# A change to a kernel

A Trainium2 kernel in raw Bass. Each change is traced through the code before it is run; then its result is given, and at the end why.

## The inputs

From the reference program:

~~~python
D_MODEL = 1024
BATCH = 1
SEQ = 1024
DEPTH = 1
H_R = 8
N_R = 64
C_R = H_R * N_R
DECAY_LORA = 64
AAA_LORA = 64
GATE_LORA = 128
RW_SIZES = (C_R, C_R, C_R, DECAY_LORA, AAA_LORA, GATE_LORA)
RW_COLS = sum(RW_SIZES)
LNX_EPS = 64e-5
H_M = 4
DK_M = 64
DV_M = 128
C_MQK = H_M * DK_M
C_MV = H_M * DV_M
ML_SIZES = (C_MQK, C_MQK, C_MV, C_MV, H_M, H_M)
ML_COLS = sum(ML_SIZES)
QK_CONV = 4
CHUNK = 64
GATE_CAP = 15.0
N_IN = RW_COLS + ML_COLS
D_MIX = C_R + C_MV
D_FF = 2816
FFN_CONV = 3
NORM_EPS = 1e-6
_first_inputs = first_inputs
_narrow_inputs = first_inputs
D_RNN = 1024
RNN_BLOCKS = 8
RNN_BLOCK_W = D_RNN // RNN_BLOCKS
CONV_W = 4
LRU_C = 8.0
N_HEADS = 8
QK_NOPE = 128
QK_ROPE = 64
QK_DIM = QK_NOPE + QK_ROPE
V_DIM = 128
Q_LORA = 256
KV_LORA = 256
ROPE_THETA = 10000.0
Q_BLOCK = 128
N_GROUPS = 8
EXPERTS_PER_GROUP = 8
N_EXPERTS = N_GROUPS * EXPERTS_PER_GROUP
TOP_K = 2
D_EXPERT = 256
MOE_BLOCK = 128
EPS = 1e-6
_drawn_inputs = setup_inputs
def setup_inputs(seed=0):
    out = dict(first_inputs(seed))
    for name, value in second_inputs(seed + 1).items():
        if name != "x":
            out[name + "_2"] = value
    return out
def setup_inputs(seed=0):
    import zlib
    import numpy as np
    out = dict(_drawn_inputs(seed))
    spreads = {}
    factors = {'conv_b_2': 7.234,
     'lru_ba_2': 64.0,
     'lru_bx_2': 64.0,
     'q_norm_g_2': 8.0,
     'kv_norm_g_2': 8.0,
     'qk_norm_q_g_2': 8.0,
     'qk_norm_k_g_2': 8.0,
     'router_bg_2': 64.0,
     'router_be_2': 64.0,
     'lru_wa_2': 4.461,
     'norm2_g_2': 4.715}
    for name, (base, spread) in spreads.items():
        noise = np.random.default_rng([zlib.crc32(name.encode()), seed]).standard_normal(out[name].shape)
        drawn = base * np.exp(spread * noise) if base else spread * noise
        out[name] = __import__('jax').numpy.asarray(drawn.astype(out[name].dtype))
    for name, factor in factors.items():
        out[name] = (out[name] * factor).astype(out[name].dtype)
    return out
~~~

## The kernel

This version passes the check below. Parts that the changes do not touch are left out, as marked.

~~~python
import math
from contextlib import ExitStack
import numpy as np
import concourse.bass as bass
from concourse import mybir
F32 = mybir.dt.float32
F32R = mybir.dt.float32r
I32 = mybir.dt.int32
U32 = mybir.dt.uint32
ALU = mybir.AluOpType
ACT = mybir.ActivationFunctionType
AX = mybir.AxisListType
P = 128
SEQ = 1024
HALF = 512
DM = 1024
DT = DM // P
ALIGN = 128
# ... lines 19 to 24 left out
    def sem(name):
        held.append(nc.alloc_semaphore(f"{prefix}_{name}"))
        return held[-1]
# ... lines 28 to 35 left out
def split_matmuls(pe, out, w_hi, w_lo, x_hi, x_lo, first, last, reopened=False):
# ... lines 37 to 39 left out
def keep_clock(pe, out, C, n, width=HALF):
# ... lines 41 to 48 left out
    at, table = 0, {}
# ... lines 50 to 54 left out
        table[name] = at
# ... lines 56 to 59 left out
    at, table = 0, {}
# ... lines 61 to 63 left out
        table[name] = at
        at += n
    return table, at
CONST, NCONST = _const_table()
# ... lines 68 to 104 left out
def lay_out(a):
# ... lines 106 to 108 left out
    L = {k: np.asarray(x)[0] for k, x in a.items() if k not in ("x", "norm_f_g", "positions_2")}
# ... lines 110 to 126 left out
    gates = np.concatenate([w_in[:, 3328:3332], z(28), w_in[:, 3332:3336], z(92)], 1)
# ... lines 128 to 139 left out
    router = np.concatenate([L["router_wg_2"], L["router_we_2"][:, turned_over]], 1)
    router = np.transpose(np.reshape(router, (8, P, 72)), (1, 0, 2)).reshape(P, 8 * 72)
    w13 = np.concatenate([L["exp_w1_2"], L["exp_w3_2"]], 2)
    w13 = np.ascontiguousarray(np.transpose(np.reshape(w13, (8, 8, 8, P, 512))[:, ::-1], (1, 0, 3, 2, 4))).reshape(64 * P, 4096)
    ew2 = np.ascontiguousarray(np.transpose(np.reshape(L["exp_w2_2"], (8, 8, 2, P, DM))[:, ::-1], (1, 0, 3, 2, 4))).reshape(64 * P, 2048)
# ... lines 145 to 157 left out
        self.eng, self.sem, self.n = eng, sem, 0
# ... lines 159 to 167 left out
def mlstm_stage(nc, proj, rows_src, dec_src, y_out, V, C):
# ... lines 169 to 174 left out
    with ExitStack() as ctx:
        sb = lambda n, s, d=F32: ctx.enter_context(nc.sbuf_tensor(f"ml_{n}", s, d, align_bytes=phase(s)))
        sem = stage_semaphores(nc, ctx, "ml")
# ... lines 178 to 188 left out
        den, den2, den_sq, v_sum, rms, inv = (sb(n, [P, DT]) for n in ("den", "den2", "den_sq", "v_sum", "rms", "inv"))
# ... lines 190 to 206 left out
        stored = [sem(f"stored{i}") for i in range(2)]
# ... lines 208 to 488 left out
CH = 64
NCH = SEQ // CH
def rwkv_scan_stage(nc, scr, masks, cat, first_w, early, have, V, C):
    NB, NL = SEQ // P, LEVELS - 1
    BUFS = 3
    BANK_T, BANK_X, BANK_Z, BANK_Y, BANK_S, BANK_M = 0, 2, 4, 5, 6, 7
    with ExitStack() as ctx:
        sb = lambda n, s, d=F32: ctx.enter_context(nc.sbuf_tensor(f"rs_{n}", s, d, align_bytes=phase(s)))
        sem = stage_semaphores(nc, ctx, "rs")
# ... lines 498 to 500 left out
        scale = sb("scale", [P, 4, NCH])
# ... lines 502 to 512 left out
        sq, rms, inv = (sb(n, [P, 4, 2, CH]) for n in ("sq", "rms", "inv"))
# ... lines 514 to 516 left out
        ahead = [(first_w[j], have["w_raw"][:, j, :], have["w_hi"][:, j, :], have["w_lo"][:, j, :]) for j in range(2)]
        ahead += [(cat[4 + k], c_raw[:, k, :], early[:, 0, k, :], early[:, 1, k, :]) for k in range(4)]
        ahead_loaded, ahead_hi, ahead_lo = [sem(f"ahead_loaded{i}") for i in range(len(ahead))], sem("ahead_hi"), sem("ahead_lo")
        ps = ctx.enter_context(nc.psum_tensor("rs_ps", [P, 8, 512], F32))
        loaded = [sem(f"loaded{i}") for i in range(BUFS)]
        kv_loaded = [sem(f"kv_loaded{i}") for i in range(BUFS)]
        stored = [sem("stored")]
# ... lines 524 to 540 left out
        half = lambda b, f: ps[:, b, f * 256:(f + 1) * 256].rearrange("p (m t) -> p m t", m=4)
# ... lines 542 to 914 left out
        def _(pool):
# ... lines 916 to 946 left out
            last = (NB - 1) % BUFS
# ... lines 948 to 961 left out
GROUPS = 3
SLOTS = 2 * GROUPS
# ... lines 964 to 969 left out
PAIRS = N_EXP // 2 + EXTRA + OVER_PAIRS
# ... lines 971 to 973 left out
def norm_dense_stage(nc, name, src, w, order, gain, eps_col, V, C, params, out, make_side, inner=None):
    KT, NH = DT, 2
    NT = len(order)
    vecs, consts, vecs_in, consts_in = params
    ones, ident = C[:, CONST["ones"]:CONST["ones"] + P], C[:, CONST["ident"]:CONST["ident"] + P]
    with ExitStack() as ctx:
        sb = lambda n, s, d=F32: ctx.enter_context(nc.sbuf_tensor(f"{name}_{n}", s, d, align_bytes=phase(s)))
        sem = stage_semaphores(nc, ctx, name)
# ... lines 982 to 997 left out
        rms, inv = sb("rms", [P, DT]), sb("inv", [P, DT])
# ... lines 999 to 1003 left out
        stored = [sem(f"stored{i}") for i in range(2)]
# ... lines 1005 to 1017 left out
        kept = [i for i in range(NT) if side.target(i) is None]
# ... lines 1019 to 1222 left out
def feed_stage(nc, cat, xT, w_out, w_up, w_down, x1, x2, gated, next_w, early, kept, V, C):
    KF, CHUNKS, READY, HK = 22, 3, 2, DT // 2
    K_ORDER = [4, 5, 6, 7, 0, 1, 2, 3]
    NP, RING = 7, 6
# ... lines 1227 to 1238 left out
    with ExitStack() as ctx:
        sb = lambda n, s, d=F32: ctx.enter_context(nc.sbuf_tensor(f"ff_{n}", s, d, align_bytes=phase(s)))
        sem = stage_semaphores(nc, ctx, "ff")
# ... lines 1242 to 1254 left out
        rms, inv = sb("rms", [P, DT]), sb("inv", [P, DT])
# ... lines 1256 to 1308 left out
        w_loaded, up_loaded, aux_loaded, x_loaded, stored, x1_stored, g_stored = (
            [sem(f"{n}{i}") for i in range(2)] for n in ("w_loaded", "up_loaded", "aux_loaded", "x_loaded", "stored", "x1_stored", "g_stored"))
# ... lines 1311 to 1328 left out
        def source(q):
            i, s = divmod(q, NP)
            ra, rb = up_raw[i % 2][:, 0, :], up_raw[i % 2][:, 1, :]
            of = sums_of if i else first_sums
# ... lines 1333 to 1951 left out
        def _(pool):
# ... lines 1953 to 1955 left out
            def combine(i, j):
                half = NP * (i - 1)
                ra, rb = up_raw[i % 2][:, 0, :], up_raw[i % 2][:, 1, :]
                of = sums_of if i else first_sums
# ... lines 1960 to 2063 left out
class RwkvSide(Side):
    def __init__(self, nc, lora, w_up_g, scr, proj, ml_rows, ml_dec, V, C, sb, sem, aux, ring, sq, sq_sum, acc_free):
        self.nc, self.lora, self.w_up_g, self.scr, self.V, self.C, self.aux, self.acc_free = nc, lora, w_up_g, scr, V, C, aux, acc_free
        self.proj, self.ml_rows, self.ml_dec = proj, ml_rows, ml_dec
        self.lora_w, self.upg_w = sb("lora_w", [P, 512]), sb("upg_w", [P, 512])
        self.pre, self.mine = sb("pre", [P, SEQ + 3]), sb("mine", [P, SEQ])
        self.wa, self.gl, self.kx, self.a_, self.g, self.reset = (sb(n, [P, SEQ]) for n in ("wa", "gl", "kx", "a", "g", "reset"))
# ... lines 2071 to 2092 left out
        self.v_stored, self.g_stored, self.kt_stored, self.last_stored = (sem(n) for n in ("v_stored", "g_stored", "kt_stored", "last_stored"))
# ... lines 2094 to 2112 left out
        self.o_buf, self.kept, self.stored = o_buf, kept, stored
# ... lines 2114 to 2136 left out
    def tensor(self, pe, i):
        nc, aux = self.nc, self.aux
        ones = self.C[:, CONST["head_ones"]:CONST["head_ones"] + P]
        half = lambda h: slice(h * HALF, (h + 1) * HALF)
# ... lines 2141 to 2248 left out
        nc, V = self.nc, self.V
# ... lines 2250 to 2303 left out
        nc, st, V, aux, acc_free = self.nc, self.st, self.V, self.aux, self.acc_free
# ... lines 2305 to 2414 left out
def second_projection_stage(nc, src, w, order, eps_col, V, C, out, inner_rows, have, lru_w, hg, positions, trig, kpe_at):
    KT, NT, NU, NS, CW = DT, len(order), (len(order) - 1) // 2, 3, 3 * P
# ... lines 2417 to 2427 left out
    with ExitStack() as ctx:
        sb = lambda n, s, d=F32: ctx.enter_context(nc.sbuf_tensor(f"in2_{n}", s, d, align_bytes=phase(s)))
        sem = stage_semaphores(nc, ctx, "in2")
# ... lines 2431 to 2441 left out
        rms, inv, inv_f, inv_sq, mean_2 = (sb(n, [P, DT]) for n in ("rms", "inv", "inv_f", "inv_sq", "mean_2"))
# ... lines 2443 to 2455 left out
        sp_, m8, m16, p8 = sb("sp", [P, 4, DT]), sb("m8", [P, DT]), sb("m16", [P, DT]), sb("p8", [P, DT])
# ... lines 2457 to 2460 left out
        stored, hg_stored, gate_w_loaded = ([sem(f"{n}{i}") for i in range(2)] for n in ("stored", "hg_stored", "gate_w"))
# ... lines 2462 to 2469 left out
        s_ready, q_hi, q_lo, used, p1_kept, taken, tile_done, last_ready, last_done = (
# ... lines 2471 to 3066 left out
def latent_attention_stage(nc, proj, latents, w_q, w_kv, trig, out, first_w, hg, ahead, places, V, C):
# ... lines 3068 to 3074 left out
    with ExitStack() as ctx:
        sb = lambda n, s, d=F32: ctx.enter_context(nc.sbuf_tensor(f"at_{n}", s, d, align_bytes=phase(s)))
        over = lambda n, place, s, d=F32: nc.alloc_sbuf_tensor_at(f"at_{n}", s, d, offset=place)
        sem = stage_semaphores(nc, ctx, "at")
# ... lines 3079 to 3116 left out
        stored = [sem(f"stored{i}") for i in range(2)]
# ... lines 3118 to 3328 left out
        def _(act):
# ... lines 3330 to 3336 left out
            def high_latent(k):
                act.wait_ge(x_loaded[k], 16)
                nc.scalar.activation(x_hi[:, k, :], x_raw[:, k, :], ACT.Copy, scale=V[:, gains[k]:gains[k] + 1]).then_inc(x_hi_done, 1)
            def square_latent(k):
                nc.scalar.activation(x_sq[:, k, :], x_raw[:, k, :], ACT.Square).then_inc(x_squared, 1)
            def take_query(g, f):
# ... lines 3343 to 3348 left out
                nc.scalar.activation(q_g[:, g % 2, fs(f)], q_bank(g, f), ACT.Copy, scale=col("qg_n")).then_inc(q_evicted, 1)
            def take_key(g, f):
# ... lines 3351 to 3356 left out
                nc.scalar.activation(k_g[:, g % 2, fs(f)], k_bank(g, f), ACT.Copy, scale=col("kg_n")).then_inc(k_evicted, 1)
# ... lines 3358 to 3365 left out
            def evict_values(j):
                i, t = divmod(j, NQ)
                act.wait_ge(v_made, j + 1)
                nc.scalar.activation(v_tok[:, 4 * i:4 * i + 4, t * P:(t + 1) * P], v_bank(j).rearrange("p (h d) -> p h d", h=4), ACT.Copy,
                                     scale=kv_inv[:, t:t + 1]).then_inc(v_copied, 1)
# ... lines 3371 to 3375 left out
            def rates(g):
                act.wait_ge(logs_ready, 2 * g + 2)
                nc.scalar.activation(k_sq[:, :], k_sq[:, :], ACT.Exp, scale=-0.5).then_inc(roots_ready, 1)
                if g:
                    act.wait_ge(scales_ready, g)
                nc.scalar.activation(q_inv[:, :], q_root[:, :], ACT.Exp, scale=-0.5).then_inc(roots_ready, 1)
            def probs(h, b):
# ... lines 3383 to 3387 left out
                nc.scalar.activation(pr[:, u, 0:w], score[:, u, 0:w], ACT.Exp, bias=bias[:, n:n + 1],
                                     scale=q_scale[:, h % 2, b:b + 1], accum_out=total[:, n:n + 1]).then_inc(prob_ready, 1)
# ... lines 3390 to 3416 left out
            nc.scalar.activation(kv_rms[:, :], ob[:, 0:NQ], ACT.Sqrt, bias=eps, scale=1.0 / LAT).then_inc(kv_rms_ready, 1)
# ... lines 3418 to 3462 left out
        def _(pe):
            last = [lambda: None]
# ... lines 3465 to 3494 left out
            def value(j):
                i, t = divmod(j, NQ)
                if i == 0:
                    if j >= 2:
                        pe.wait_ge(v_copied, j - 1)
                    if j == NQ - 1:
                        last[0] = lambda: pe.wait_ge(v_copied, NQ)
# ... lines 3502 to 3639 left out
                if b == 7 and g + 1 < H:
                    key(g + 1, 1)
                if (h, b, 1) in late_v:
                    value(late_v[h, b, 1])
# ... lines 3644 to 3650 stand in the diff
        sb = lambda n, s, d=F32: ctx.enter_context(nc.sbuf_tensor(f"mr_{n}", s, d, align_bytes=phase(s)))
        sem = stage_semaphores(nc, ctx, "mr")
        tiles = lambda t: t[:, :].rearrange("p (k c) -> p k c", c=SEQ)
        w_raw, w_front, _, a_hi = ahead
        a_lo, b_hi, b_lo = (nc.alloc_sbuf_tensor_at(f"mr_{n}", [P, KT, SEQ], F32R, offset=at[n]) for n in ("a_lo", "b_hi", "b_lo"))
        x = tiles(wide["b_hi"])
# ... lines 3657 to 3675 left out
        def scratch(*shape):
            n = math.prod(shape)
            flat = wide["w"][:, used[0]:used[0] + n]
            used[0] += n
            return flat if len(shape) == 1 else flat.rearrange({2: "p (a b) -> p a b", 3: "p (a b c) -> p a b c"}[len(shape)],
                                                              **dict(zip("bc" if len(shape) == 3 else "b", shape[1:])))
# ... lines 3682 to 3719 left out
        stored = [sem(f"stored{i}") for i in range(2)]
# ... lines 3721 to 3723 left out
                             "acc_ready", "acc_free", "sig_ready"))
        rows_loaded, h0_ready = sem("rows_loaded"), sem("h0_ready")
        r_loaded, bias_loaded, wg_ready, sq_ready, sum_ready, ss_ready, rms_ready, rstd_ready, steps = (
# ... lines 3727 to 3733 stand in the diff
        ones = C[:, CONST["ones"]:CONST["ones"] + P]
        iota = C[:, CONST["iota128"]:CONST["iota128"] + P]
        block = ctx.enter_context(nc.Block(no_gpsimd_drain=True))
        @block.sync
        def _(sp):
# ... lines 3739 to 3742 left out
            def weights(e, first):
                if first:
                    sp.dma_start(wa[e], w13[e * P:(e + 1) * P, :]).then_inc(wa_loaded[e], 16)
                else:
                    sp.dma_start(wb[e], ew2[e * P:(e + 1) * P, :]).then_inc(wb_loaded[e], 16)
            for k in range(READY, KT):
                if k >= 4:
                    sp.wait_ge(x_split, k - 3)
                sp.dma_start(raw[k % 4], hg[k]).then_inc(x_loaded[k % 4], 16)
            load(2)
            sp.wait_ge(x_split, KT)
            for k in range(KT):
                if k >= 2:
                    sp.wait_ge(b_split, k - 1)
                sp.dma_start(raw[k % 2], att[k]).then_inc(b_loaded[k % 2], 16)
# ... lines 3758 to 3771 left out
        def _(act):
# ... lines 3773 to 3775 left out
                    act.wait_ge(acc_ready, 2 * (j - 2))
                nc.scalar.copy(w_hi[j % 3], w_raw[:, j % 2, :]).then_inc(w_hi_done, 1)
            def gate(i):
# ... lines 3779 to 3784 stand in the diff
            nc.scalar.copy(sum_w[:, 1, :], C[:, CONST["before"]:CONST["before"] + P]).then_inc(sum_w_ready, 1)
            for k in range(READY, KT):
                act.wait_ge(x_loaded[k % 4], 16 * ((k - READY) // 4 + 1))
# ... lines 3788 to 3811 left out
            nc.scalar.activation(rms[:, :], ss[:, 0:DT], ACT.Sqrt,
                                 bias=C[:, CONST["eps6"]:CONST["eps6"] + 1], scale=1.0 / DM).then_inc(rms_ready, 1)
# ... lines 3814 to 3816 left out
            for t in range(DT):
                u = t % 2
                act.wait_ge(tr_ready, t + 1)
                nc.scalar.activation(ut[t], tr[:, 2 * u:2 * u + 2, :].rearrange("p a b -> p (a b)"), ACT.Copy,
                                     scale=rstd[:, t:t + 1]).then_inc(tr_read, 1)
                act.wait_ge(tr_read, t + 1)
                act.dma_start(u_tok[t * P:(t + 1) * P, :], ut[t]).then_inc(ut_stored[t], 16)
# ... lines 3824 to 3828 left out
            act.dma_start(table[:, 0:2, :], ids[:, N_EXP // 2 - 4:N_EXP // 2 - 2, :]).then_inc(ids_kept, 16)
            act.dma_start(table[:, 2:2 + OVER_PAIRS, :], ids[:, OVER_AT:, :]).then_inc(ids_kept, 16)
            act.dma_start(table[:, 2 + OVER_PAIRS:, :], ids[:, 0:4, :]).then_inc(ids_kept, 16)
        @block.tensor
        def _(pe):
# ... lines 3834 to 3890 left out
            pe.wait_ge(sum_w_ready, 2)
# ... lines 3892 to 3894 left out
            mm.then_inc(count_ready, 1)
# ... lines 3896 to 3913 left out
        def _(dve):
# ... lines 3915 to 3974 left out
            nc.vector.reciprocal(rstd[:, :], rms[:, :]).then_inc(rstd_ready, 1)
# ... lines 3976 to 3978 left out
            for b in range(2):
                half = slice(4 * b, 4 * b + 4)
# ... lines 3981 to 3995 left out
            dve.sem_inc(key_ready, 1)
# ... lines 3997 to 4009 left out
            dve.sem_inc(hot_ready, 1)
            st.link(tt(rat[:, :], m2[:, :], m1[:, :], ALU.subtract))
            dve.sem_inc(key_ready, 1)
# ... lines 4013 to 4021 left out
            dve.wait_ge(count_ready, 1)
# ... lines 4023 to 4082 left out
            dve.sem_inc(ids_ready, 1)
# ... lines 4084 to 4086 left out
            dve.sem_inc(ids_ready, 1)
# ... lines 4088 to 4107 left out
        def _(pool):
# ... lines 4109 to 4111 left out
            def load_br(n):
                pool.wait_ge(stored[n % 2], 16 * (n // 2 + 1))
                pool.dma_start(raw[n % 2], br_a[n]).then_inc(br_loaded[n % 2], 16)
            load_aux(0)
            load_aux(1)
            for i in range(DT):
                pool.wait_ge(acc_free, 2 * i + 2)
                pool.dma_start(br_a[i], o_buf[:, i % 2, :]).then_inc(stored[i % 2], 16)
# ... lines 4120 to 4127 left out
                    pool.wait_ge(m_ready, n + 1)
                    load_br(n + 2)
            for n in range(DT):
                pool.wait_ge(acc_free, 2 * (2 * DT + n) + 2)
# ... lines 4132 to 4143 stand in the diff
    with ExitStack() as ctx:
        sb = lambda n, s, d=F32: ctx.enter_context(nc.sbuf_tensor(f"ex_{n}", s, d, align_bytes=phase(s)))
# ... lines 4146 to 4151 stand in the diff
        assert next_place(nc) <= kept_from - 512
        rows_at = lambda t: kept[:, KEPT[t], :]
        xp = ctx.enter_context(nc.psum_tensor("ex_xp", [P, 2, 512], F32))
        ap_ = ctx.enter_context(nc.psum_tensor("ex_ap", [P, 512], F32))
        hp = ctx.enter_context(nc.psum_tensor("ex_hp", [P, 512], F32))
        yp = ctx.enter_context(nc.psum_tensor("ex_yp", [P, 2, 512], F32))
        stored = [sem(f"stored{i}") for i in range(2)]
        i_loaded = [sem(f"i_loaded{i}") for i in range(2)]
        y_got = [[sem(f"y{j}_got{t}") for t in range(DT)] for j in range(2)]
        xp_ready, xT_ready, ap_ready, s1_ready, h_ready, hp_ready, hT_ready, yp_ready, y_low, y_high, wait_held = (
            sem(n) for n in ("xp_ready", "xT_ready", "ap_ready", "s1_ready", "h_ready", "hp_ready", "hT_ready", "yp_ready",
                             "y_low", "y_high", "wait_held"))
# ... lines 4164 to 4169 stand in the diff
        pair_at = dict(zip(plain, list(range(GROUPS)) + list(range(GROUPS + EXTRA, NP_))))
        pair_at.update({t: GROUPS + i for i, t in enumerate(DOUBLES)})
        passes = [(pair, t) for t in range(TAIL) for pair in [pair_at[t]] + [NP_ + i for i, d in enumerate(DOUBLES) if d == t]]
        NS = len(passes)
        last_of = {t: s for s, (_, t) in enumerate(passes)}
        coming = [pair for pair, _ in passes] + [TAIL, TAIL + 1]
# ... lines 4176 to 4178 left out
        BEFORE = {last_of[TAIL + q - GROUPS]: q for q in range(2)}
        LAST_GROUPS = ((TAIL + 2) % GROUPS, LOOP_GROUPS[0])
        wa_free, wb_free = ([sem(f"{n}_free{q}") for q in range(2)] for n in ("wa", "wb"))
        def rest(eng, body):
            n = eng.value_load(blk_expert[0:1, P:P + 1], min_val=1, max_val=MORE)
            with eng.Fori(0, n) as i:
# ... lines 4185 to 4190 stand in the diff
        def _(sp):
            def load(a_free, b_free, a_before, b_before, g, at):
                e = [sp.value_load(blk_expert[0:1, bass.ds(at + u, 1)], min_val=0, max_val=N_EXP - 1) for u in range(2)]
                for u in range(2):
# ... lines 4195 to 4197 left out
                    sp.dma_start(wa[s], w13[bass.ds(e[u] * P, P), :]).then_inc(wa_loaded[s], 16)
                for u in range(2):
# ... lines 4200 to 4202 left out
                    sp.dma_start(wb[s], ew2[bass.ds(e[u] * P, P), :]).then_inc(wb_loaded[s], 16)
            for p in range(2):
                sp.wait_ge(gathered[p], 16)
            for s in range(4, SLOTS):
                sp.dma_start(wa[s], w13[s * P:(s + 1) * P, :]).then_inc(wa_loaded[s], 16)
            for s in range(4, SLOTS):
                sp.dma_start(wb[s], ew2[s * P:(s + 1) * P, :]).then_inc(wb_loaded[s], 16)
            for t in range(GROUPS, TAIL):
                gone = last_of[t - GROUPS] + 1
                load(ap_ready, yp_ready, gone, gone, t % GROUPS, 2 * pair_at[t])
            n = rest(sp, lambda p, i, q: load(wa_free[q], wb_free[q], i + 1, i + 1, LOOP_GROUPS[q], 4 * i + 2 * (TAIL + q)))
            gone = last_of[TAIL + 2 - GROUPS] + 1
            load(ap_ready, yp_ready, gone, gone, LAST_GROUPS[0], 2 * NP_ - 4 + 2 * OVER_PAIRS)
# ... lines 4216 to 4223 stand in the diff
            sp.wait_ge(o_stored, 16 * DT)
        @block.gpsimd
        def _(pool):
            def gather(rows, q):
                pool.indirect_dma_start(xb[:, q, :], None, u_tok, bass.IndirectOffsetOnAxis(rows, 0), bounds_check=SEQ - 1,
                                        oob_is_err=False).then_inc(gathered[q], 16)
            def scatter(rows, q):
                pool.indirect_dma_start(y_tok, bass.IndirectOffsetOnAxis(rows, 0), yb[:, q, :], None, bounds_check=2 * SEQ - 1,
                                        oob_is_err=False).then_inc(stored[q], 16)
            def body(p, i, q):
                half = i + NS // 2
                pool.wait_ge(gathered[q], 16 * half + 16)
                pool.wait_ge(stored[q], 16 * half)
                pool.sem_inc(wait_held, 1)
                nc.gpsimd.tensor_copy(y_row[:, q:q + 1], idx[:, q, 1:2]).then_inc(row_kept, 1)
                pool.wait_ge(row_kept, 2 * (p - NS) + 1)
                pool.sem_inc(wait_held, 1)
                pool.wait_ge(i_loaded[q], 16 * i + 16)
                pool.sem_inc(wait_held, 1)
                nc.gpsimd.tensor_copy(idx[:, q, :], coming_idx[:, q, :]).then_inc(row_kept, 1)
                pool.wait_ge(row_kept, 2 * (p - NS) + 2)
                pool.sem_inc(wait_held, 1)
                pool.dma_start(coming_idx[:, q, :], table[:, bass.ds(2 * i + (q + 4), 1), :].rearrange("p a o -> p (a o)")).then_inc(i_loaded[q], 16)
                pool.wait_ge(xp_ready, p + 1)
                pool.sem_inc(wait_held, 1)
                gather(idx[:, q, 0:1].bitcast(U32), q)
                pool.wait_ge(y_low, p + 1)
                pool.wait_ge(y_high, p + 1)
                pool.sem_inc(wait_held, 1)
                scatter(y_row[:, q:q + 1].bitcast(U32), q)
            def note_rows(at, pair, q):
                nc.gpsimd.tensor_copy(at[:, q, 0:1], tok_id[:, pair:pair + 1]).then_inc(rows_in, 1)
                nc.gpsimd.tensor_copy(at[:, q, 1:2], y_id[:, pair:pair + 1]).then_inc(rows_in, 1)
            for s in range(NS):
# ... lines 4258 to 4260 left out
                if s == GROUPS:
                    for u in range(2):
                        note_rows(idx, TAIL + u, u)
                        note_rows(last_idx, TAIL + 2 + u, u)
                    pool.wait_ge(rows_in, 8)
                    pool.wait_ge(ids_kept, 48)
                    n = pool.value_load(blk_expert[0:1, P:P + 1], min_val=1, max_val=MORE)
                    pool.dma_start(table[:, bass.ds(2 * n, 2), :], last_idx[:, :, :]).then_inc(last_kept, 16)
# ... lines 4269 to 4284 stand in the diff
                pe.wait_ge(gathered[q], 16 * half + 16)
                if not fresh:
                    pe.wait_ge(xT_ready, p)
                for k in range(DT):
                    mm = pe.transpose(xp[:, k // 4, (k % 4) * P:(k % 4 + 1) * P], xb[:, q, k * P:(k + 1) * P], ident)
                mm.then_inc(xp_ready, 1)
            def body(p, half, q, g, uses, fresh=False, frees=None, last=False):
                pe.wait_ge(xT_ready, p + 1)
                for u in range(2):
                    pe.wait_ge(wa_loaded[2 * g + u], 16 * uses + 16)
                if not fresh:
                    pe.wait_ge(h_ready, p)
                for k in range(DT):
                    for u in range(2):
                        mm = pe.matmul(ap_[u * BS:(u + 1) * BS, :], xT[:, k * P + u * BS:k * P + (u + 1) * BS],
                                       wa[2 * g + u][:, k * 512:(k + 1) * 512], start=k == 0, stop=k == DT - 1)
                mm.then_inc(ap_ready, 1)
                if frees is not None:
                    pe.wait_ge(ap_ready, p + 1)
                    pe.sem_inc(wa_free[frees], 1)
                if not last:
                    turn(p + 1, half + q, 1 - q)
                pe.wait_ge(h_ready, p + 1)
                if not fresh:
                    pe.wait_ge(hT_ready, p)
                for k in range(2):
                    mm = pe.transpose(hp[:, k * P:(k + 1) * P], h[:, k * P:(k + 1) * P], ident)
                mm.then_inc(hp_ready, 1)
                pe.wait_ge(hT_ready, p + 1)
                for u in range(2):
                    pe.wait_ge(wb_loaded[2 * g + u], 16 * uses + 16)
                if not fresh:
                    pe.wait_ge(y_low, p)
                    pe.wait_ge(y_high, p)
                for n in range(2):
                    for k in range(2):
                        for u in range(2):
                            mm = pe.matmul(yp[u * BS:(u + 1) * BS, n, :], hT[:, k * P + u * BS:k * P + (u + 1) * BS],
                                           wb[2 * g + u][:, k * DM + n * 512:k * DM + (n + 1) * 512], start=k == 0, stop=k == 1)
                mm.then_inc(yp_ready, 1)
                if frees is not None:
                    pe.wait_ge(yp_ready, p + 1)
                    pe.sem_inc(wb_free[frees], 1)
            turn(0, 0, 0, True)
            for s, (_, t) in enumerate(passes):
                body(s, s // 2, s % 2, t % GROUPS, t // GROUPS, s == 0, BEFORE.get(s))
            n = rest(pe, lambda p, i, q: body(p, i + NS // 2, q, LOOP_GROUPS[q], i + LOOP_USES[q], False, q))
            body(2 * n + NS, n + NS // 2, 0, LAST_GROUPS[0], (TAIL + 2) // GROUPS)
# ... lines 4333 to 4339 stand in the diff
                nc.scalar.activation(s1[:, :], ap_[:, 0:FE], ACT.Silu).then_inc(s1_ready, 1)
                act.wait_ge(hp_ready, p + 1)
# ... lines 4342 to 4356 stand in the diff
        @block.vector
        def _(dve):
            gain = V[:, VEC["norm2_2"]:VEC["norm2_2"] + DT].unsqueeze(2).to_broadcast([P, DT, P])
            def x_copy(p, fresh=False):
                dve.wait_ge(xp_ready, p + 1)
                if not fresh:
                    dve.wait_ge(ap_ready, p)
                nc.vector.tensor_tensor(xT[:, :].rearrange("p (k c) -> p k c", k=DT), xp[:, :, :].rearrange("p a (k c) -> p (a k) c", c=P), gain,
                                        ALU.mult).then_inc(xT_ready, 1)
            def first_row(t):
                dve.wait_ge(y_got[0][t], 16)
                dve.wait_ge(scaled, t + 1)
                nc.vector.scalar_tensor_tensor(out=y_at(0, t), in0=y_at(0, t), scalar=gates[:, 0, t:t + 1], in1=rows_at(t),
                                               op0=ALU.mult, op1=ALU.add).then_inc(acc_ready, 1)
            def body(p, half, q, fresh=False, last=False):
                dve.wait_ge(s1_ready, p + 1)
# ... lines 4373 to 4405 stand in the diff
    ml_rows, ml_dec = scratch("ml_rows", 5, 4, SEQ), scratch("ml_dec", 4, 4)
    cat = scratch("cat", 8, P, SEQ)
    scr = {n: scratch(n, *s) for n, s in (("ar", (4, P, 2 * SEQ)), ("bt", (4, P, SEQ)), ("kt", (4, P, SEQ)), ("v", (4, P, SEQ)),
                                          ("bonus", (4, P, SEQ)), ("g", (4, P, SEQ)), ("scale", (4, P, NCH)))}
    x1, x2 = (scratch(n, DT, P, SEQ) for n in ("x1", "x2"))
    f_rows, gated = scratch("f_rows", P, SEQ), scratch("gated", 22, P, SEQ)
    proj2 = scratch("proj2", 37, P, SEQ)
# ... lines 4413 to 4418 stand in the diff
        gates = ctx.enter_context(nc.sbuf_tensor("gates", [P, 2, DT], F32))
        C = ctx.enter_context(nc.sbuf_tensor("consts_sb", [P, NCONST], F32, align_bytes=ALIGN))
        vecs_in, consts_in = (ctx.enter_context(nc.semaphore(n)) for n in ("vecs_in", "consts_in"))
        eps = CONST["eps6"]
        norm_dense_stage(nc, "in1", a["xT"], a["w_in"], RwkvSide.ORDER, VEC["norm1"], eps, V, C, (a["vecs"], a["consts"], vecs_in, consts_in), proj,
# ... lines 4424 to 4441 left out
        wide, at = {}, {}
        def widen(n, w):
            at[n] = next_place(nc)
            wide[n] = ctx.enter_context(nc.sbuf_tensor(f"wide_{n}", [P, w], F32, align_bytes=ALIGN))
# ... lines 4446 to 4448 left out
        xb = ctx.enter_context(nc.sbuf_tensor("ex_xb", [P, 2, DM], F32, align_bytes=ALIGN))
        ahead = (wide["w"][:, 0:2 * SEQ].rearrange("p (k c) -> p k c", c=SEQ),
# ... lines 4451 to 4453 left out
        tok_id, y_id = (ctx.enter_context(nc.sbuf_tensor(n, [P, PAIRS], I32)) for n in ("tok_id", "y_id"))
        rms = ctx.enter_context(nc.sbuf_tensor("row_rms", [P, DT], F32))
        blk_expert = ctx.enter_context(nc.sbuf_tensor("blk_expert", [1, P + 1], I32))
        for n in ("a_lo", "b_hi", "b_lo"):
            widen(n, 8192)
        wa = [wide[n][:, u * 4096:(u + 1) * 4096] for n in ("b_lo", "a_hi", "b_hi") for u in range(2)]
        wb = [wide["a_lo"][:, u * 2048:(u + 1) * 2048] for u in range(4)] + [wide["w"][:, u * 2048:(u + 1) * 2048] for u in range(2)]
        kept_from = next_place(nc) + 16 * SEQ
        kept = nc.alloc_sbuf_tensor_at("kept_rows", [P, DT, DM], F32, offset=kept_from)
        wa_loaded = [ctx.enter_context(nc.semaphore(f"wa_loaded{i}")) for i in range(SLOTS)]
        wb_loaded = [ctx.enter_context(nc.semaphore(f"wb_loaded{i}")) for i in range(SLOTS)]
# ... lines 4465 to 4472 stand in the diff
    nc = bacc.Bacc("TRN2", target_bir_lowering=False, num_devices=1)
    arrays = {f"in_{k}": v for k, v in lay_out(inputs).items()}
    aps = {k[3:]: nc.dram_tensor(k, v.shape, mybir.dt.from_np(v.dtype), kind="ExternalInput").ap() for k, v in arrays.items()}
    out = nc.dram_tensor("out", (SEQ, DM), F32, kind="ExternalOutput").ap()
# ... lines 4477 to 4479 left out
~~~

## The check

Each version is built for the chip and then run in the instruction-level simulator with its race detector on. The run must end, and the outputs must be finite and agree with the reference within bounds. A version can fail by a data race, a semaphore race, a deadlock, NaN or inf, wrong values, a read of memory that it has not written, or a refusal by the build. The simulator fills memory that was never written with NaN and refuses most reads of bytes that still belong to an earlier tile.

## Change 1, to the kernel above

~~~diff
--- before.py
+++ after.py
@@ -3644,7 +3644,7 @@
             transposes(*every[-1])
             values(*every[-2])
             values(*every[-1])
-def merge_stage(nc, hg, att, x2, f_rows, proj, w, br_a, router, router_b, w13, ew2, ahead, wide, at, kept, wa, wb, wa_loaded, wb_loaded, xb, gathered, u_tok, table,
+def merge_stage(nc, hg, att, x2, f_rows, proj, w, br_a, router, router_b, w13, ew2, ahead, wide, at, kept, wa, wb, wa_loaded, wb_loaded, xb, gathered, u_tok, y_tok, table,
                 tok_id, y_id, gates, rms, blk_expert, ids_kept, V, C):
     NT, KT, READY = 3 * DT, DT, 2
     with ExitStack() as ctx:
@@ -3727,7 +3727,7 @@
             sem(n) for n in ("r_loaded", "bias_loaded", "wg_ready", "sq_ready", "sum_ready", "ss_ready", "rms_ready", "rstd_ready", "steps"))
         lp_ready, lgs_ready, lt_ready, tr_ready, tr_read, key_ready, exp_done = (
             sem(n) for n in ("lp_ready", "lgs_ready", "lt_ready", "tr_ready", "tr_read", "key_ready", "exp_done"))
-        sum_w_ready, count_ready = sem("sum_w_ready"), sem("count_ready")
+        sum_w_ready, count_ready, y_blank = (sem(n) for n in ("sum_w_ready", "count_ready", "y_blank"))
         hot_ready, rank_ready, bcol_ready, brow_ready, onehot_ready, slots_ready, ids_ready = (
             sem(n) for n in ("hot_ready", "rank_ready", "bcol_ready", "brow_ready", "onehot_ready", "slots_ready", "ids_ready"))
         ident = C[:, CONST["ident"]:CONST["ident"] + P]
@@ -3779,6 +3779,10 @@
                 act.wait_ge(aux_loaded[i % 2], 16 * (i // 2 + 1))
                 nc.scalar.activation(aux[:, i % 2, :], aux[:, i % 2, :], ACT.Sigmoid).then_inc(sig_ready, 1)
             act.dma_start(wg[:, :], router).then_inc(r_loaded, 16)
+            nothing = C[P // 2:P, CONST["row_sel"]:CONST["row_sel"] + HALF].unsqueeze(1).to_broadcast([P // 2, 2 * DT, HALF])
+            seconds = y_tok[:, :].rearrange("(a p j) (h c) -> j h p a c", p=P // 2, j=2, h=2)[1]
+            for h in range(2):
+                act.dma_start(seconds[h], nothing).then_inc(y_blank, 16)
             act.dma_start(br[:, :], router_b.partition_broadcast(P)).then_inc(bias_loaded, 16)
             act.dma_start(rows_f[:, :], f_rows).then_inc(rows_loaded, 16)
             nc.scalar.copy(sum_w[:, 0, :], ones).then_inc(sum_w_ready, 1)
@@ -4132,12 +4136,13 @@
                 if n + 2 < DT:
                     load_aux(2 * DT + n + 2)
             pool.wait_ge(ids_ready, 1)
+            pool.wait_ge(y_blank, 32)
             for t in range(DT):
                 pool.wait_ge(ut_stored[t], 16)
             for p in range(2):
                 pool.indirect_dma_start(xb[:, p, :], None, u_tok, bass.IndirectOffsetOnAxis(tok_id[:, p:p + 1].bitcast(U32), 0),
                                         bounds_check=SEQ - 1, oob_is_err=False).then_inc(gathered[p], 16)
-def expert_stage(nc, u_tok, table, w13, ew2, wa, wb, wa_loaded, wb_loaded, xb, gathered, y_tok, kept, kept_from, out, tok_id, y_id, gates, rms, blk_expert, ids_kept,
+def expert_stage(nc, u_tok, tok_scale, table, w13, ew2, wa, wb, wa_loaded, wb_loaded, xb, gathered, y_tok, kept, kept_from, out, tok_id, y_id, gates, rms, blk_expert, ids_kept,
                  V, C):
     FE = 256
     NP_ = N_EXP // 2
@@ -4146,6 +4151,7 @@
         sem = stage_semaphores(nc, ctx, "ex")
         idx, last_idx, y_row = sb("idx", [P, 2, 2], I32), sb("last_idx", [P, 2, 2], I32), sb("y_row", [P, 2], I32)
         coming_idx = sb("coming_idx", [P, 2, 2], I32)
+        scale, slot_scale, first_at = sb("scale", [P, DT, 3]), sb("slot_scale", [P, 3]), sb("first_at", [P, 1], I32)
         xT = sb("xT", [P, DT * P])
         s1, h, hT = sb("s1", [P, FE]), sb("h", [P, FE]), sb("hT", [P, 2 * P])
         yb = sb("yb", [P, 2, DM])
@@ -4164,6 +4170,9 @@
         last_kept = sem("last_kept")
         rows_in, acc_ready, o_ready, o_stored, row_kept, scaled = (
             sem(n) for n in ("rows_in", "acc_ready", "o_ready", "o_stored", "row_kept", "scaled"))
+        scale_ready, scale_stored, slot_clear, slot_got, first_ready, first_got, slot_ready, last_ready, last_stored = (
+            sem(n) for n in ("scale_ready", "scale_stored", "slot_clear", "slot_got", "first_ready", "first_got", "slot_ready", "last_ready",
+                             "last_stored"))
         ident = C[:, CONST["ident"]:CONST["ident"] + P]
         TAIL = NP_ - 4
         plain = [t for t in range(NP_) if t not in DOUBLES]
@@ -4185,6 +4194,7 @@
                 for q in range(2):
                     body(2 * i + NS + q, i, q)
             return n
+        slot_first, slot_rest = (wb[2 * ((TAIL + 1) % GROUPS) + u][:, 0:DM] for u in range(2))
         y_at = lambda j, t: wa[2 * ((TAIL + 1 + j) % GROUPS) + t // 4][:, (t % 4) * DM:(t % 4 + 1) * DM]
         block = ctx.enter_context(nc.Block(no_gpsimd_drain=True))
         @block.sync
@@ -4216,8 +4226,10 @@
             load(wa_free[0], wb_free[0], n + 1, n + 1, LAST_GROUPS[1], 2 * NP_ - 2 + 2 * OVER_PAIRS)
             rows = y_tok[:, :].rearrange("(t p j) d -> t p j d", p=P, j=2)
             for j in range(2):
-                for u in range(2):
-                    sp.wait_ge(stored[u], 16 * n + 16 * (NS // 2 + j))
+                sp.wait_ge(stored[0], 16 * n + 16 * (NS // 2 + j))
+                sp.sem_inc(wait_held, 1)
+                if j == 0:
+                    sp.wait_ge(stored[1], 16 * n + 16 * (NS // 2))
                     sp.sem_inc(wait_held, 1)
                 for t in range(DT):
                     sp.dma_start(y_at(j, t), rows[t, :, j, :]).then_inc(y_got[j][t], 16)
@@ -4269,16 +4281,33 @@
                 pool.wait_ge(y_low, s + 1)
                 pool.wait_ge(y_high, s + 1)
                 scatter(y_id[:, coming[s]:coming[s] + 1].bitcast(U32), q)
+                if s == GROUPS + 1:
+                    nc.gpsimd.memset(slot_scale[:, :], 0.0).then_inc(slot_clear, 1)
+                    pool.wait_ge(slot_clear, 1)
+                    pool.wait_ge(scale_stored, 16)
+                    pool.indirect_dma_start(slot_scale[:, :], None, tok_scale, bass.IndirectOffsetOnAxis(tok_id[:, NP_ - 1:NP_].bitcast(U32), 0),
+                                            bounds_check=SEQ - 1, oob_is_err=False).then_inc(slot_got, 16)
                 if s == 2 * GROUPS:
                     pool.wait_ge(last_kept, 16)
                     for u in range(2):
                         pool.dma_start(coming_idx[:, u, :], table[:, 2 + u, :]).then_inc(i_loaded[u], 16)
             n = rest(pool, body)
             for q in range(2):
-                pool.wait_ge(y_low, 2 * n + (NS + q + 1))
-                pool.wait_ge(y_high, 2 * n + (NS + q + 1))
+                pool.wait_ge(stored[q], 16 * n + 16 * (NS // 2))
                 pool.sem_inc(wait_held, 1)
-                scatter(y_id[:, TAIL + 2 + q:TAIL + 3 + q].bitcast(U32), q)
+            pool.wait_ge(first_ready, 1)
+            pool.indirect_dma_start(slot_first, None, y_tok, bass.IndirectOffsetOnAxis(first_at[:, 0:1].bitcast(U32), 0), bounds_check=2 * SEQ - 1,
+                                    oob_is_err=False).then_inc(first_got, 16)
+            pool.wait_ge(y_low, 2 * n + (NS + 1))
+            pool.sem_inc(wait_held, 1)
+            pool.wait_ge(y_high, 2 * n + (NS + 1))
+            pool.sem_inc(wait_held, 1)
+            scatter(y_id[:, TAIL + 2:TAIL + 3].bitcast(U32), 0)
+            pool.wait_ge(last_ready, 1)
+            pool.wait_ge(o_stored, 16 * DT)
+            pool.indirect_dma_start(out, bass.IndirectOffsetOnAxis(tok_id[:, NP_ - 1:NP_].bitcast(U32), 0), yb[:, 1, :], None, bounds_check=SEQ - 1,
+                                    oob_is_err=False).then_inc(last_stored, 16)
+            pool.wait_ge(last_stored, 16)
         @block.tensor
         def _(pe):
             def turn(p, half, q, fresh=False):
@@ -4333,7 +4362,7 @@
             body(2 * n + (NS + 1), n + NS // 2, 1, LAST_GROUPS[1], n + LOOP_USES[0], last=True)
         @block.scalar
         def _(act):
-            def body(p, half, q, fresh=False):
+            def body(p, half, q, fresh=False, last=False):
                 act.wait_ge(ap_ready, p + 1)
                 if not fresh:
                     act.wait_ge(h_ready, p)
@@ -4342,15 +4371,19 @@
                 if not fresh:
                     act.wait_ge(yp_ready, p)
                 nc.scalar.copy(hT[:, :], hp[:, 0:2 * P]).then_inc(hT_ready, 1)
+                if last:
+                    return
                 act.wait_ge(yp_ready, p + 1)
                 if not (isinstance(half, int) and half == 0):
                     act.wait_ge(stored[q], 16 * half)
                 nc.scalar.copy(yb[:, q, 0:512], yp[:, 0, :]).then_inc(y_low, 1)
+            act.wait_ge(scale_ready, 3)
+            act.dma_start(tok_scale[:, :].rearrange("(t p) c -> p t c", p=P), scale[:, :, :]).then_inc(scale_stored, 16)
             for s in range(NS):
                 body(s, s // 2, s % 2, s == 0)
             n = rest(act, lambda p, i, q: body(p, i + NS // 2, q))
             for q in range(2):
-                body(2 * n + (NS + q), n + NS // 2, q)
+                body(2 * n + (NS + q), n + NS // 2, q, last=q == 1)
             for t in range(DT):
                 act.wait_ge(o_ready, t + 1)
                 act.dma_start(out[t * P:(t + 1) * P, :], y_at(1, t)).then_inc(o_stored, 16)
@@ -4373,33 +4406,45 @@
                 if not fresh:
                     dve.wait_ge(hp_ready, p)
                 nc.vector.tensor_tensor(h[:, :], ap_[:, FE:2 * FE], s1[:, :], ALU.mult).then_inc(h_ready, 1)
-                if not last:
-                    x_copy(p + 1)
-                else:
-                    for t in range(LEAD):
-                        first_row(t)
+                if last:
+                    return
+                x_copy(p + 1)
                 dve.wait_ge(yp_ready, p + 1)
                 if not (isinstance(half, int) and half == 0):
                     dve.wait_ge(stored[q], 16 * half)
                 nc.vector.tensor_copy(yb[:, q, 512:], yp[:, 1, :]).then_inc(y_high, 1)
-            LEAD = 3
+            LEAD = 4
+            for c, of in enumerate((rms[:, :], gates[:, 0, :], gates[:, 1, :])):
+                nc.vector.tensor_copy(scale[:, :, c], of).then_inc(scale_ready, 1)
+            nc.vector.tensor_scalar(first_at[:, :], tok_id[:, NP_ - 1:NP_], 1, None, ALU.logical_shift_left).then_inc(first_ready, 1)
             x_copy(0, True)
             for s in range(NS):
                 body(s, s // 2, s % 2, s == 0)
                 if 1 <= s <= DT:
                     nc.vector.tensor_scalar(rows_at(s - 1), rows_at(s - 1), rms[:, s - 1:s], None, ALU.mult).then_inc(scaled, 1)
             n = rest(dve, lambda p, i, q: body(p, i + NS // 2, q))
-            for q in range(2):
-                body(2 * n + (NS + q), n + NS // 2, q, last=q == 1)
-            for t in range(LEAD, LEAD + 2):
+            body(2 * n + NS, n + NS // 2, 0)
+            dve.wait_ge(slot_got, 16)
+            nc.vector.tensor_scalar(slot_rest, xb[:, 1, :], slot_scale[:, 0:1], None, ALU.mult).then_inc(slot_ready, 1)
+            for t in range(LEAD):
+                first_row(t)
+            dve.wait_ge(first_got, 16)
+            dve.wait_ge(slot_ready, 1)
+            nc.vector.scalar_tensor_tensor(out=slot_rest, in0=slot_first, scalar=slot_scale[:, 1:2], in1=slot_rest, op0=ALU.mult,
+                                           op1=ALU.add).then_inc(slot_ready, 1)
+            body(2 * n + (NS + 1), n + NS // 2, 1, last=True)
+            for t in range(LEAD, DT):
                 first_row(t)
             for t in range(DT):
                 dve.wait_ge(y_got[1][t], 16)
                 dve.wait_ge(acc_ready, t + 1)
                 nc.vector.scalar_tensor_tensor(out=y_at(1, t), in0=y_at(1, t), scalar=gates[:, 1, t:t + 1], in1=y_at(0, t),
                                                op0=ALU.mult, op1=ALU.add).then_inc(o_ready, 1)
-                if t + LEAD + 2 < DT:
-                    first_row(t + LEAD + 2)
+            dve.wait_ge(yp_ready, 2 * n + (NS + 2))
+            dve.sem_inc(wait_held, 1)
+            dve.wait_ge(slot_ready, 2)
+            nc.vector.scalar_tensor_tensor(out=yb[:, 1, :], in0=yp[:, :, :].rearrange("p a b -> p (a b)"), scalar=slot_scale[:, 2:3], in1=slot_rest,
+                                           op0=ALU.mult, op1=ALU.add).then_inc(last_ready, 1)
 def program(nc, a, out):
     scratch = lambda name, *shape, d=F32: nc.dram_tensor(f"s_{name}", shape, d, kind="Internal").ap()
     proj = scratch("proj", 27, P, SEQ)
@@ -4413,6 +4458,7 @@
     hg, br_a, att = (scratch(n, DT, P, SEQ) for n in ("hg", "br_a", "att"))
     trig = scratch("trig", 3, P, SEQ)
     u_tok, y_tok = scratch("u_tok", SEQ, DM), scratch("y_tok", 2 * SEQ, DM)
+    tok_scale = scratch("tok_scale", SEQ, 3)
     table = scratch("table", P, OVER_PAIRS + 6, 2, d=I32)
     with ExitStack() as ctx:
         V = ctx.enter_context(nc.sbuf_tensor("vecs_sb", [P, NVEC], F32))
@@ -4465,8 +4511,8 @@
         gathered = [ctx.enter_context(nc.semaphore(f"gathered{i}")) for i in range(2)]
         ids_kept = ctx.enter_context(nc.semaphore("ids_kept"))
         merge_stage(nc, hg, att, x2, f_rows, proj2, [a["w_rnn_o"], a["w_mla_o"], a["w_out2"]], br_a, a["router"], a["router_b"], a["w13"], a["ew2"],
-                    ahead, wide, at, kept, wa, wb, wa_loaded, wb_loaded, xb, gathered, u_tok, table, tok_id, y_id, gates, rms, blk_expert, ids_kept, V, C)
-        expert_stage(nc, u_tok, table, a["w13"], a["ew2"], wa, wb, wa_loaded, wb_loaded, xb, gathered, y_tok, kept, kept_from, out, tok_id, y_id, gates, rms, blk_expert, ids_kept, V, C)
+                    ahead, wide, at, kept, wa, wb, wa_loaded, wb_loaded, xb, gathered, u_tok, y_tok, table, tok_id, y_id, gates, rms, blk_expert, ids_kept, V, C)
+        expert_stage(nc, u_tok, tok_scale, table, a["w13"], a["ew2"], wa, wb, wa_loaded, wb_loaded, xb, gathered, y_tok, kept, kept_from, out, tok_id, y_id, gates, rms, blk_expert, ids_kept, V, C)
 def kernel(**inputs):
     import concourse.bacc as bacc
     from concourse.bass_utils import run_bass_kernel_spmd
~~~

### Trace

1. The hunks in order.
 - `merge_stage` gains `y_tok` and the semaphore `y_blank`.
 - Scalar queue: two DMAs write the odd rows of `y_tok` from `C`, +16 each.
 - Pool waits `y_blank` 32 before the first gathers.
 - `expert_stage` gains `tok_scale`, three small SBUF tensors, nine semaphores, and `slot_first`/`slot_rest` over `wb`.
 - SP: the j=1 loads drop the final wait on `stored[1]`.
 - Pool: gather of `slot_scale`, gather of `slot_first`, one ordinary scatter for pair TAIL+2, and for the last pair an indirect write to `out`.
 - Scalar: the last body stops after `hT`; `tok_scale` is stored early.
 - Vector: `scale`, `first_at`, `slot_rest`, a reordered tail, and a final operation reading `yp`.
 - `program` adds `tok_scale` and passes the arguments.

2. Blank shapes. `y_tok` has 2048 rows = a·64·2, so a=16 = `2 * DT`. Index `[1]` takes j=1 and `seconds[h]` is [64,16,512], the shape of `nothing`. A repeated source is allowed by the Trainium skill's DMA page; the destination names each element once. The constants behind `row_sel` are on left-out lines. Only rows for last-pair tokens keep the blank, and these are overwritten later in `out`, so finiteness is enough for them.

3. Can a blank land over a result? Two DMAs give 32, and `pool.wait_ge(y_blank, 32)` is the full count. All `y_tok` scatters are later on pool. Closed.

4. Is a last-pair slot always the second of its token? `lay_out` reverses the expert within each group and makes it the major axis, so N_EXP=64 indices are e'·8+g. The last pair is e'=7. With both experts in one group, the other lies in an earlier e'. The old code loaded the j=0 rows after `16 * n + 16 * (NS // 2)`, before the last two scatters, so row 2·tok is never written by pairs 30 and 31. `first_at = tok_id << 1`, gate 0 on the first row and gate 1 on the last product fit that.

5. Padding slots. If `tok_id` is out of bounds there, `slot_scale` stays at the memset 0, `slot_first` keeps old finite weights, and the write to `out` is skipped. The value comes from left-out lines. The token gathers already carry `bounds_check=SEQ - 1, oob_is_err=False`, which points to out-of-range ids; the line itself is unseen.

6. `slot_scale`. Vector writes three columns of `scale`, `scale_ready` 3; scalar stores it, `scale_stored` 16. At s=4 pool does the memset, waits `slot_clear`, then `scale_stored`, then gathers. The columns are rms, gate 0, gate 1. `dve.wait_ge(slot_got, 16)` precedes the first read.

7. Does `slot_first` overwrite live weights? NP_=32, TAIL=28, so (29)%3=2 gives wb[4], wb[5]. The last passes use `LAST_GROUPS` = (0, `LOOP_GROUPS[0]`). The latter's definition is left out, but `y_at(0, t)` already reuses wa group 2 at the same moment, so group 2 is idle after the loop. Pool waits both `stored[q]` at 16n+16·NS/2, which follows `yp_ready` 2n+NS, the last matmul on wb[4]/wb[5]. For `slot_rest`, vector has waited `yp_ready` 2n+NS+1 inside `body(2 * n + NS, ...)`. Closed.

8. `xb[:, 1, :]` as `slot_rest` input. That body ends with `x_copy(p + 1)`, waiting `xp_ready` 2n+NS+2; PE raised it after `gathered[1]` for the last pair. No later gather writes `xb`. Multiplying by rms restores the row just as `rows_at(s - 1)` is scaled. Closed.

9. `slot_first` gather against the TAIL+2 scatter: pool does not wait `first_got` between them. The gather reads even rows; by step 4 the scatter writes odd rows only. SP's j=0 loads overlapped such scatters already. The bytes are disjoint.

10. SP loads. For j=0 both counts are 16n+16·NS/2. For j=1, `stored[0]` is 16 higher, reached by pool's remaining scatter. `stored[1]` gets no further increment, and the new code asks for none. The group 0 bytes for `y_at(1, t)` are free, since that scatter follows pass 2n+NS.

11. Is there a cycle? Vector tail: body(2n+NS), `slot_got`, four `first_row` (needs the j=0 loads, which need only loop scatters and `wa_free`/`wb_free` n+1), `first_got` (pool needs loop scatters and `first_ready`), then the last body. Pool's TAIL+2 scatter needs `y_low`/`y_high` 2n+NS+1, both raised before vector's new waits. PE's last `yp` matmuls need those same counts, and the scalar last body still raises `hT_ready`. `yp_ready` 2n+NS+2 arrives; `last_ready` needs it and `slot_ready` 2. `o_stored` needs `o_ready` 1..8, raised before the final vector operation. No cycle.

12. Can the final vector write to `yb[:, 1, :]` race the old scatter from it? The last body no longer waits `stored[1]`. But `dve.wait_ge(first_got, 16)` follows a gather that pool issued after `stored[1]` had its full count, so the order is transitive. Scalar's last write to that half is before that scatter too.

13. The operation reads `yp` over two banks as its only PSUM tensor input, after PE has finished; `slot_rest` is SBUF. Legal by the PSUM page. `slot_ready` 1 and 2 guard both same-engine reads of `slot_rest`. `first_at` is an integer shift by an immediate in bit mode, exact.

14. `out`: eight row DMAs, then pool waits `o_stored` 128 before the indirect write, then `last_stored`. Ordered; ids in the last pair are unique per token by step 4.

15. Space. The limit after `kept_from - 512` is 16384−512 = 15872 bytes. Large tensors: xT 4096, s1 1024, h 1024, hT 1024, yb 8192 = 15360. Small ones before: 16+16+8+16; added: 96, 12, 4. At a 32-byte pad the small ones take 128+96+32+32 = 288, and xT rounded to 128 starts at 384: 15744, within. If `phase` returned 128 for small shapes, seven slots take 896: 16256, over, and the assert would stop the build; the old total would then be exactly 15872. `phase` is left out, so this stays open. Small tensors such as `gates` are allocated with no alignment argument, which suggests that only wide ones need it.

16. Weighing. No fault follows from the printed lines. The riskiest new access is the final write of `yb[:, 1, :]`, closed by `dve.wait_ge(first_got, 16)`. Open points are padding ids and the space assert. The forecast is a pass.

Verdict before the run: it passes the check (chance of passing: 80 in 100).

### Result

The version passed the check. It also gave the right result on a Trainium2 chip.

## Why change 1 passed

A near version produced NaN or inf:

~~~text
NonfiniteError: s_y_tok has 4096 nan elements, 3.125%
~~~

From that version to this one (the hunks that bear on the fault; 2 others are left out):

~~~diff
--- before.py
+++ after.py
@@ -3728,5 +3728,5 @@
         lp_ready, lgs_ready, lt_ready, tr_ready, tr_read, key_ready, exp_done = (
             sem(n) for n in ("lp_ready", "lgs_ready", "lt_ready", "tr_ready", "tr_read", "key_ready", "exp_done"))
-        sum_w_ready, count_ready = sem("sum_w_ready"), sem("count_ready")
+        sum_w_ready, count_ready, y_blank = (sem(n) for n in ("sum_w_ready", "count_ready", "y_blank"))
         hot_ready, rank_ready, bcol_ready, brow_ready, onehot_ready, slots_ready, ids_ready = (
             sem(n) for n in ("hot_ready", "rank_ready", "bcol_ready", "brow_ready", "onehot_ready", "slots_ready", "ids_ready"))
@@ -3780,4 +3780,8 @@
                 nc.scalar.activation(aux[:, i % 2, :], aux[:, i % 2, :], ACT.Sigmoid).then_inc(sig_ready, 1)
             act.dma_start(wg[:, :], router).then_inc(r_loaded, 16)
+            nothing = C[P // 2:P, CONST["row_sel"]:CONST["row_sel"] + HALF].unsqueeze(1).to_broadcast([P // 2, 2 * DT, HALF])
+            seconds = y_tok[:, :].rearrange("(a p j) (h c) -> j h p a c", p=P // 2, j=2, h=2)[1]
+            for h in range(2):
+                act.dma_start(seconds[h], nothing).then_inc(y_blank, 16)
             act.dma_start(br[:, :], router_b.partition_broadcast(P)).then_inc(bias_loaded, 16)
             act.dma_start(rows_f[:, :], f_rows).then_inc(rows_loaded, 16)
@@ -4133,4 +4137,5 @@
                     load_aux(2 * DT + n + 2)
             pool.wait_ge(ids_ready, 1)
+            pool.wait_ge(y_blank, 32)
             for t in range(DT):
                 pool.wait_ge(ut_stored[t], 16)
~~~

The easiest place to break is the odd rows of `y_tok`. The last pair no longer scatters there; its result goes straight to `out` from `yb[:, 1, :]`. SP still loads every row with `sp.dma_start(y_at(j, t), rows[t, :, j, :])`, so the last pair's second rows are read though no scatter wrote them.

The near version lacks the two DMAs of `nothing` into `seconds[h]` and pool's `pool.wait_ge(y_blank, 32)`. Its message gives 4096 NaN elements, 3.125%. That makes 131072 elements, the size of one 128 by 1024 load, and 4096 is four whole rows of 1024. Likely these are four last-pair tokens of one tile at j=1; the message does not name the load.

Here the blank makes all odd rows finite. The wait for 32, both DMAs in full, keeps it before every scatter, as the DMA page requires: only the full count says data has landed. The rows of `out` computed from blanks are replaced after `pool.wait_ge(o_stored, 16 * DT)`. The deciding rule is from the task's check and the message: DRAM never written holds NaN, and a read of it fails even if the result is later replaced.

The trace in hindsight. The forecast was right. Step 2 decided it, saying that last-pair rows keep the blank and need only be finite, and step 3 ordered the blank before the scatters. Step 8 is inexact in one point: the body does not end with `x_copy(p + 1)`, since it then waits `yp_ready` and copies half of `yb`; its conclusion stands. The recounts agree: a=16, `wb[4]` and `wb[5]`, counts 32 and 128, small tensors 288 bytes padded, 15744 against 15872. Step 15's doubt is settled: the assert held. Steps 4, 5, 7 and 15 leaned on left-out lines: the router's choice, padding ids, `LOOP_GROUPS` and `phase`. The pass supports 4 and 7 for these inputs; how padding ids are coded is still not shown.

To carry over. When a change stops writing some rows of a DRAM scratch tensor but a bulk load still reads all of them, find who writes those rows first and the full-count wait that orders that write before the scatters, even if the results are later overwritten.
